# A change to a kernel

A Trainium2 kernel in Tile. Each change is traced through the code before it is run; then its result is given, and at the end why.

## The reference

~~~python
import jax, jax.numpy as jnp
from jax import lax
import numpy as np
D_MODEL = 1024
BATCH = 1
SEQ = 2048
DEPTH = 1
CHUNK = 64
HEAD_DIM = 64
N_HEADS_SB = 4
N_HEADS_CH = 8
CONV_CH = 256
CONV_WIDTH = 3
N_PREV_CHUNKS = 8
BAND = (N_PREV_CHUNKS + 1) * CHUNK
REL_CLIP = 128
Q_BLOCK = 128
D_SB = N_HEADS_SB * HEAD_DIM
D_CH = N_HEADS_CH * HEAD_DIM
D_MIX = D_SB + D_CH + CONV_CH
D_IN = 3 * D_SB + 3 * D_CH + 3 * CONV_CH
N_OUT_GROUPS = D_MIX // HEAD_DIM
D_FF = ((8 * D_MODEL // 3 + 255) // 256) * 256
EPS = 1e-6
kernel_name = "hybrid_stickbreak_chunkattn_shortconv_block"
def rmsnorm(x, w):
    xf = x.astype(jnp.float32)
    y = xf * lax.rsqrt(jnp.mean(xf * xf, axis=-1, keepdims=True) + EPS)
    return (y * w.astype(jnp.float32)).astype(x.dtype)
def group_rmsnorm(y, w):
    b, s, _ = y.shape
    yg = y.astype(jnp.float32).reshape(b, s, N_OUT_GROUPS, HEAD_DIM)
    yg = yg * lax.rsqrt(jnp.mean(yg * yg, axis=-1, keepdims=True) + EPS)
    return (yg.reshape(b, s, D_MIX) * w.astype(jnp.float32)).astype(y.dtype)
def to_heads(t):
    b, s, _ = t.shape
    return t.reshape(b, s, -1, HEAD_DIM).transpose(0, 2, 1, 3)
def from_heads(t):
    b, h, s, d = t.shape
    return t.transpose(0, 2, 1, 3).reshape(b, s, h * d)
def stick_breaking_attention(q, k, v):
    b, h, s, d = q.shape
    n = s // Q_BLOCK
    qb = (q.astype(jnp.float32) * (d ** -0.5)).reshape(b, h, n, Q_BLOCK, d)
    kb = k.astype(jnp.float32).reshape(b, h, n, Q_BLOCK, d)
    vb = v.astype(jnp.float32).reshape(b, h, n, Q_BLOCK, d)
    idx = jnp.arange(Q_BLOCK)
    after_mat = (idx[:, None] > idx[None, :]).astype(jnp.float32)
    diag_mask = idx[None, :] < idx[:, None]
    out = jnp.zeros((b, h, n, Q_BLOCK, d), jnp.float32)
    carry = jnp.zeros((b, h, n, Q_BLOCK), jnp.float32)
    for o in range(n):
        z = jnp.einsum('bhnqd,bhnkd->bhnqk', qb[:, :, o:], kb[:, :, :n - o])
        log_rest = jax.nn.log_sigmoid(-z)
        if o == 0:
            log_rest = jnp.where(diag_mask, log_rest, 0.0)
        after = jnp.einsum('bhnqj,js->bhnqs', log_rest, after_mat) + carry[:, :, o:, :, None]
        w = jnp.exp(jax.nn.log_sigmoid(z) + after)
        if o == 0:
            w = jnp.where(diag_mask, w, 0.0)
        out = out.at[:, :, o:].add(jnp.einsum('bhnqk,bhnkd->bhnqd', w, vb[:, :, :n - o]))
        carry = carry.at[:, :, o:].add(jnp.sum(log_rest, axis=-1))
    return out.reshape(b, h, s, d).astype(v.dtype)
def chunked_relpos_attention(q, k, v, rel_bias):
    b, h, s, d = q.shape
    nc = s // CHUNK
    pad = N_PREV_CHUNKS * CHUNK
    qc = (q.astype(jnp.float32) * (d ** -0.5)).reshape(b, h, nc, CHUNK, d)
    kpad = jnp.pad(k, ((0, 0), (0, 0), (pad, 0), (0, 0))).reshape(b, h, nc + N_PREV_CHUNKS, CHUNK, d)
    vpad = jnp.pad(v, ((0, 0), (0, 0), (pad, 0), (0, 0))).reshape(b, h, nc + N_PREV_CHUNKS, CHUNK, d)
    band_idx = jnp.arange(nc)[:, None] + jnp.arange(N_PREV_CHUNKS + 1)[None, :]
    kb = kpad[:, :, band_idx].reshape(b, h, nc, BAND, d).astype(jnp.float32)
    vb = vpad[:, :, band_idx].reshape(b, h, nc, BAND, d).astype(jnp.float32)
    scores = jnp.einsum('bhcqd,bhckd->bhcqk', qc, kb)
    p = jnp.arange(CHUNK)[:, None]
    m = jnp.arange(BAND)[None, :]
    rel = jnp.clip(N_PREV_CHUNKS * CHUNK + p - m, -REL_CLIP, REL_CLIP) + REL_CLIP
    bias = rel_bias.astype(jnp.float32)[:, rel]
    valid = jnp.repeat(band_idx >= N_PREV_CHUNKS, CHUNK, axis=1)
    scores = jnp.where(valid[None, None, :, None, :], scores + bias[None, :, None], -jnp.inf)
    probs = jax.nn.softmax(scores, axis=-1)
    out = jnp.einsum('bhcqk,bhckd->bhcqd', probs, vb)
    return out.reshape(b, h, s, d).astype(v.dtype)
def short_conv_mixer(gate_b, gate_c, xc, conv_w):
    hc = gate_c * xc
    y = lax.conv_general_dilated(
        hc, conv_w[:, None, :].astype(hc.dtype), window_strides=(1,),
        padding=[(CONV_WIDTH - 1, 0)], dimension_numbers=('NWC', 'WIO', 'NWC'),
        feature_group_count=CONV_CH)
    return gate_b * y
def swiglu(x, w_gate, w_up, w_down):
    return (jax.nn.silu(x @ w_gate) * (x @ w_up)) @ w_down
def setup_inputs(seed: int = 0) -> dict:
    key = jax.random.key(seed)
    ks = jax.random.split(key, 14)
    f32 = jnp.float32
    def gain(k, n):
        return 1.0 + 0.02 * jax.random.normal(k, (DEPTH, n), f32)
    return {
        "x": jax.random.normal(ks[0], (BATCH, SEQ, D_MODEL), f32),
        "attn_norm_w": gain(ks[1], D_MODEL),
        "w_in": jax.random.normal(ks[2], (DEPTH, D_MODEL, D_IN), f32) * D_MODEL ** -0.5,
        "q_norm_w": gain(ks[3], HEAD_DIM),
        "k_norm_w": gain(ks[4], HEAD_DIM),
        "rel_bias": 0.1 * jax.random.normal(ks[5], (DEPTH, N_HEADS_CH, 2 * REL_CLIP + 1), f32),
        "conv_w": jax.random.normal(ks[6], (DEPTH, CONV_WIDTH, CONV_CH), f32) * CONV_WIDTH ** -0.5,
        "out_norm_w": gain(ks[7], D_MIX),
        "w_out": jax.random.normal(ks[8], (DEPTH, D_MIX, D_MODEL), f32) * D_MIX ** -0.5,
        "ffn_norm_w": gain(ks[9], D_MODEL),
        "w_gate": jax.random.normal(ks[10], (DEPTH, D_MODEL, D_FF), f32) * D_MODEL ** -0.5,
        "w_up": jax.random.normal(ks[11], (DEPTH, D_MODEL, D_FF), f32) * D_MODEL ** -0.5,
        "w_down": jax.random.normal(ks[12], (DEPTH, D_FF, D_MODEL), f32) * D_FF ** -0.5,
    }
def reference(x, attn_norm_w, w_in, q_norm_w, k_norm_w, rel_bias, conv_w, out_norm_w,
              w_out, ffn_norm_w, w_gate, w_up, w_down):
    widths = [D_SB] * 3 + [D_CH] * 3 + [CONV_CH] * 3
    split_points = [int(v) for v in np.cumsum(widths)[:-1]]
    for l in range(DEPTH):
        h = rmsnorm(x, attn_norm_w[l])
        proj = h @ w_in[l]
        (q_a, k_a, v_a, q_b, k_b, v_b, g_b, g_c, x_c) = jnp.split(proj, split_points, axis=-1)
        y_sb = from_heads(stick_breaking_attention(to_heads(q_a), to_heads(k_a), to_heads(v_a)))
        qh = rmsnorm(to_heads(q_b), q_norm_w[l])
        kh = rmsnorm(to_heads(k_b), k_norm_w[l])
        y_ch = from_heads(chunked_relpos_attention(qh, kh, to_heads(v_b), rel_bias[l]))
        y_cv = short_conv_mixer(g_b, g_c, x_c, conv_w[l])
        y = group_rmsnorm(jnp.concatenate([y_sb, y_ch, y_cv], axis=-1), out_norm_w[l])
        x = x + y @ w_out[l]
        x = x + swiglu(rmsnorm(x, ffn_norm_w[l]), w_gate[l], w_up[l], w_down[l])
    return x
_drawn_inputs = setup_inputs
def setup_inputs(seed=0):
    import zlib
    import numpy as np
    out = dict(_drawn_inputs(seed))
    spreads = {}
    factors = {'q_norm_w': 4.525,
     'k_norm_w': 5.723,
     'out_norm_w': 3.726,
     'ffn_norm_w': 5.106,
     'rel_bias': 3.528}
    for name, (base, spread) in spreads.items():
        noise = np.random.default_rng([zlib.crc32(name.encode()), seed]).standard_normal(out[name].shape)
        drawn = base * np.exp(spread * noise) if base else spread * noise
        out[name] = __import__('jax').numpy.asarray(drawn.astype(out[name].dtype))
    for name, factor in factors.items():
        out[name] = (out[name] * factor).astype(out[name].dtype)
    return out
~~~

## The kernel

This version passes the check below. Parts that the changes do not touch are left out, as marked.

~~~python
from contextlib import ExitStack
from itertools import chain, islice
import concourse.bass as bass
import concourse.tile as tile
from concourse import mybir
from concourse._compat import with_exitstack
from concourse.masks import make_identity
F32 = mybir.dt.float32
F32R = mybir.dt.float32r
F16 = mybir.dt.float16
BF16 = mybir.dt.bfloat16
I32 = mybir.dt.int32
# ... lines 13 to 15 left out
D = 1024
KT = D // 128
HD = 64
EPS = 1e-6
NEG = -1e30
NEVER = -1e37
WSC = float(2 ** 14)
DOWN = float(2 ** -15)
GRP = 512
CW = 640
def run_all(steps):
    for _ in steps:
        pass
# ... lines 29 to 31 left out
def trunk(ctx: ExitStack, tc: tile.TileContext, x, anw, w_in, qnw, knw, biasx, conv_w, onw, w_out,
          fnw, w_gate, w_up, w_down, out):
    nc = tc.nc
    NTOK = x.shape[0]
    NB = NTOK // 128
# ... lines 37 to 40 left out
    HT = NTOK // 2
# ... lines 42 to 45 left out
    consts = ctx.enter_context(tc.tile_pool(name="consts", bufs=1))
    hp = ctx.enter_context(tc.tile_pool(name="hp", bufs=1))
    wp = ctx.enter_context(tc.tile_pool(name="wp", bufs=8))
    xp = ctx.enter_context(tc.tile_pool(name="xp", bufs=6))
    sp = ctx.enter_context(tc.tile_pool(name="sp", bufs=4))
    dp = ctx.enter_context(tc.tile_pool(name="dp", bufs=1, space=bass.MemoryType.DRAM))
    ps = ctx.enter_context(tc.tile_pool(name="ps", bufs=1, space=bass.MemoryType.PSUM))
    ident = consts.tile([128, 128], F32, name="ident")
# ... lines 54 to 66 left out
    qks = consts.tile([128, 3], F32, name="qks")
    halo = consts.tile([128, 2, 2], F32, name="halo")
    nc.vector.memset(halo, 0.0)
# ... lines 70 to 81 stand in the diff
        y = small(n, name + "y")
        t = small(n, name + "t")
        nc.vector.tensor_scalar(y.bitcast(I32), a.bitcast(I32), 1, None, op0=ALU.logical_shift_right)
        nc.vector.tensor_scalar(y.bitcast(I32), y.bitcast(I32), -1.0,
                                float(0x5F3759DF + 2 ** 30 - 2 ** 22), op0=ALU.mult, op1=ALU.add)
        for i in range(3):
            if n == 1:
                nc.vector.tensor_scalar(t, y, y, a, op0=ALU.mult, op1=ALU.mult)
            else:
                nc.vector.tensor_tensor(t, y, y, ALU.mult)
                nc.vector.tensor_tensor(t, t, a, ALU.mult)
            if i < 2:
                nc.vector.scalar_tensor_tensor(y, t, 1.5, y, op0=ALU.add, op1=ALU.mult)
            else:
                nc.vector.scalar_tensor_tensor(t, t, 0.5, y, op0=ALU.add, op1=ALU.mult)
                nc.vector.tensor_tensor(y, y, t, ALU.add)
        return y
# ... lines 99 to 105 left out
    def block(key):
        def cols(w, k, c, n):
# ... lines 108 to 119 left out
        ks = [slice(4 * i, 4 * i + 4) for i in range(2)]
# ... lines 121 to 127 left out
    wd = {}
    DS = {}
    INV = {}
    def descale(key, i):
        ds, one = DS[key]
        return ds[:, 0:1] if one else ds[:, i:i + 1]
# ... lines 134 to 162 stand in the diff
                    w = wp.tile([128, 2, D], F16, name="w16", tag="w16")
                    nc.sync.dma_start(w, t)
                    made.append(w)
# ... lines 166 to 180 stand in the diff
                                    op0=ALU.logical_shift_right)
            nc.vector.tensor_scalar(sc[:, :c].bitcast(I32), t[:, :c].bitcast(I32), -1.0, 204.0,
                                    op0=ALU.mult, op1=ALU.add)
            nc.vector.tensor_scalar(sc[:, :c].bitcast(I32), sc[:, :c].bitcast(I32), 23, None,
                                    op0=ALU.logical_shift_left)
# ... lines 186 to 216 stand in the diff
    def load_down(f, low):
        raw = wp.tile([128, D], F32, name="wr", tag="wr", bufs=4)
        nc.sync.dma_start(raw, w_down[f * 128:(f + 1) * 128, :])
        hi = wp.tile([128, D], F32R, name="wh", tag="w16")
        nc.scalar.copy(hi, raw)
        lo = wp.tile([128, D], F32R, name="wl", tag="w16")
        low.tensor_tensor(lo, raw, f32(hi), ALU.subtract)
        return hi, lo
    def hcols(g):
        return hp.tile([128, KT, GRP], F16, name=f"hh{g % len(HALVES[0])}"), \
            hp.tile([128, KT, GRP], F16, name=f"hl{g % len(HALVES[0])}")
# ... lines 228 to 242 stand in the diff
        gt = xp.tile([128, D], F32, name="gain", tag="gain", bufs=1)
        nc.sync.dma_start(gt, bass.AP(tensor=w.tensor, offset=w.offset, ap=[[0, 128], [1, D]]))
        if key not in GS:
            gs = consts.tile([128, 2], F32, name=f"gs{key}")
            m = small(1, "gm")
            nc.vector.tensor_reduce(m, gt, axis=AX.X, op=ALU.max, apply_absolute_value=True)
            nc.vector.tensor_scalar(m, m, 1e-30, None, op0=ALU.max)
            t = gs[:, 0:1].bitcast(I32)
            nc.vector.tensor_scalar(t, m.bitcast(I32), 23, None, op0=ALU.logical_shift_right)
            nc.vector.tensor_scalar(t, t, -1.0, float(2 * 127 + 9), op0=ALU.mult, op1=ALU.add)
            nc.vector.tensor_scalar(t, t, 23, None, op0=ALU.logical_shift_left)
            nc.vector.reciprocal(gs[:, 1:2], gs[:, 0:1])
            GS[key] = gs
            INV[key] = gs[:, 1:2]
        nc.vector.tensor_scalar(gt, gt, GS[key][:, 0:1], None, op0=ALU.mult)
# ... lines 258 to 272 stand in the diff
            nc.tensor.matmul(o, sh(k), ml(k), start=False, stop=False)
            nc.tensor.matmul(o, sl(k), mh(k), start=False, stop=(k == n - 1))
            yield cost
    VS = {}
    ZS = {}
# ... lines 278 to 283 left out
    def late_consts():
# ... lines 285 to 303 left out
        nc.vector.reciprocal(qks[:, 1:2], qks[:, 0:1])
        nc.vector.tensor_scalar(qks[:, 2:3], qks[:, 1:2], -1.0, None, op0=ALU.mult)
# ... lines 306 to 323 stand in the diff
                yield from self.ahead()
        def beside(self, steps):
            more = iter(()) if self.patient else self.ahead()
            self.patient = False
            for i, c in enumerate(steps):
                yield c
# ... lines 330 to 361 stand in the diff
            for t in range(0, 4, 2):
# ... lines 363 to 376 stand in the diff
        nc.scalar.activation(st[:, 0, :], src, AF.Copy, scale=scale)
        nc.vector.scalar_tensor_tensor(st[:, 1, :], src, scale, st[:, 0, :], op0=ALU.mult, op1=ALU.subtract)
        for part in range(2):
            nc.sync.dma_start(d[pair, half, part][:, c:c + GRP], st[:, part, :])
    def v_block(H, groups, W, c0, head0, prep=None):
# ... lines 382 to 387 left out
        def use(g, t, o):
            st = ap.tile([128, 2, 4, 2, HD], F16, name="vst", tag="vst")
            ov = o.rearrange("p (n d) -> p n d", d=HD)
            sv = st.rearrange("p b h a d -> p (b h) a d")
            nc.scalar.activation(sv[:, :, 0, :], ov, AF.Copy, scale=DOWN)
            nc.vector.scalar_tensor_tensor(sv[:, :, 1, :], ov, DOWN, sv[:, :, 0, :],
                                           op0=ALU.mult, op1=ALU.subtract)
            hf, c = where(g)
            b = c // 128 + t
            nc.sync.dma_start(vd[head0, hf][:, b:b + 2], st)
        yield from proj_N(H, groups, units, use, prep)
    def stick_qk(H, groups, W, pair):
        key = ("qk", pair)
        u = W.get(key)
        if pair not in ZS:
            zs = consts.tile([128, 2], F32, name=f"zs{pair}")
# ... lines 404 to 410 left out
    def chunk_qk(H, groups, W, pair):
# ... lines 412 to 414 left out
        def use(g, t, o):
# ... lines 416 to 425 left out
            if t == 2:
                nc.vector.tensor_scalar(a, a, -0.5 / HD, -0.5 * EPS, op0=ALU.mult, op1=ALU.add)
                r = rsqrt(a, 16, "qr")
                for b in (0, 2):
                    sv = qk[b].rearrange("p (n d) -> p n d", d=HD)
                    rb = r[:, 4 * b:4 * b + 8, None]
                    nc.gpsimd.tensor_tensor(sv, sv, rb.to_broadcast([128, 8, HD]), ALU.mult)
# ... lines 433 to 443 stand in the diff
        GB = {}
        def use_gc(g, o):
            gc = ap.tile([128, 520], F32, name="gc", tag="w2")
            nc.scalar.activation(gc[:, :512], o, AF.Copy, scale=descale(("cx", b), 0))
            HC[g] = gc
        def use_xc(g, o):
# ... lines 450 to 458 left out
            nc.vector.scalar_tensor_tensor(t1[:, :512], hc[:, 2:514], cw[:, b, 0:1], t1[:, :512],
                                           op0=ALU.mult, op1=ALU.add)
            GB[g] = t1
        def use_gb(g, o):
            t1 = GB[g]
            nc.vector.scalar_tensor_tensor(t1[:, :512], o, descale(("cb", b), 0), t1[:, :512],
# ... lines 465 to 493 stand in the diff
        n = len(vs)
        def high(i):
            nc.tensor.matmul(av, wh[:, i * 128:(i + 1) * 128], vs[i], start=first and i == 0,
                             stop=last and i == n - 1 > 0)
        high(0)
        for i, v in enumerate(vs):
            nc.tensor.matmul(av[:, :HD], wl[:, i * 128:(i + 1) * 128], v[:, 0, :], start=False,
                             stop=last and n == 1)
# ... lines 502 to 551 stand in the diff
            yield piece(b, n)
            b += n
# ... lines 554 to 585 stand in the diff
        more = 0 if half == 0 else (HT if stick else 512)
        K = ap.tile([128, HT + more], F16, name="k", tag="k")
        V = ap.tile([128, (HT + more) // 128, 2, HD], F16, name="v", tag="v")
        rows = slice(head % 2 * 64, head % 2 * 64 + 64)
        for j in range(2):
            at = slice(j * 64, j * 64 + 64)
# ... lines 592 to 603 left out
        for g in groups:
# ... lines 605 to 607 left out
            for j in range(2):
                src = qd[head // 2, half, j][rows, c:c + GRP]
                for i, q in enumerate((q1, q2)):
                    at = (i + j) % 2 * 64
                    nc.sync.dma_start(q[at:at + 64, :], src)
            for t in range(3, -1, -1):
                T = g * 4 + t
                cols = slice(t * 128, (t + 1) * 128)
                if stick:
# ... lines 617 to 625 stand in the diff
            nc.scalar.activation(sq, yt[:, i * 512:(i + 1) * 512], AF.Square)
            nc.vector.reduce_sum(a[:, 8 * i:8 * i + 8], sq.rearrange("p (n d) -> p n d", d=HD), axis=AX.X)
        nc.vector.tensor_scalar(a, a, -0.5 / HD, -0.5 * EPS, op0=ALU.mult, op1=ALU.add)
        r = rsqrt(a, 16, "yr")
        yv = yt.rearrange("p (n d) -> p n d", d=HD)
        nc.vector.tensor_tensor(yv, yv, r[:, :, None].to_broadcast([128, 16, HD]), ALU.mult)
# ... lines 632 to 650 stand in the diff
                    nc.vector.scalar_tensor_tensor(xs, o.rearrange("p (b c) -> p b c", b=2),
                                                   descale(("o", cb), 0), xs, op0=ALU.mult, op1=ALU.add)
                    for b in range(2):
                        nc.sync.dma_start(x1d[T + b][:, cc], xs[:, b, :])
                yield from proj_N(H, [g], units, use, prep if cb == 0 else None)
# ... lines 656 to 669 stand in the diff
    waiting = []
    clock = [0.0]
    done = set()
    def later(after, what):
        waiting.append((clock[0] + after, what))
        waiting.sort(key=lambda w: w[0])
    def fill():
        H = [{}, {}, {}]
        W = stream
        rows = [x_rows(H[0], HALVES[0]), x_rows(H[1], HALVES[1]), y_rows(H[2], HALVES[0])]
        for half, groups in enumerate(HALVES):
# ... lines 681 to 700 left out
    HALF = [("v", C_VA), ("qk", 0), ("qk", 1), ("cx", 0), ("cb", 0), ("v", C_VB), ("cqk", 0), ("cqk", 1),
            ("v", C_VB + 256), ("cqk", 2), ("cqk", 3), ("cx", 1), ("cb", 1)]
    OUT = [("o", cb) for cb in range(4)]
    FFN = [("gu", f) for f in range(NF)]
# ... lines 705 to 715 stand in the diff
        start = 3.6 * ng + 4 * unit
        whole = 3.6 * ng + 24 * unit
        src = fill()
        def run(upto):
            while clock[0] < upto:
                c = next(src, None)
                if c is None:
                    while waiting:
                        waiting.pop(0)[1]()
                    return False
                clock[0] += c
                while waiting and waiting[0][0] <= clock[0]:
                    waiting.pop(0)[1]()
            return True
        def count(half):
            bl = [NB - 4 * g - t for g in HALVES[half] for t in range(4)]
# ... lines 732 to 752 stand in the diff
            for head in range(12):
                need = (half, head // 2 if head < 4 else 2 + (head - 4) // 2)
                while need not in done:
                    run(clock[0] + 0.5)
                for p in attend(half, groups, head):
                    if origin is None:
# ... lines 759 to 781 stand in the diff
        X1 = {}
        H = HF[half]
        def product(u, g):
            steps = hidden(u, H[g])
# ... lines 786 to 790 left out
        def silu(f, o):
            sg = fp.tile([128, GRP], F32, name="sg", tag="sg", bufs=3)
# ... lines 793 to 801 left out
        def down(fs, G, W):
            for g in groups:
                for t in range(4):
# ... lines 805 to 811 stand in the diff
                            st, en = i == 0, i == len(fs) - 1
                            nc.tensor.matmul(o, gh[:, cs], wh[:, cc], start=st, stop=False)
                            nc.tensor.matmul(o, gh[:, cs], wl[:, cc], start=False, stop=False)
                            nc.tensor.matmul(o, gl[:, cs], wh[:, cc], start=False, stop=en)
# ... lines 816 to 820 left out
        ygain = []
        for fs in sets:
            G = {f: {} for f in fs}
            if half == 0 and prev is not None and blocks:
# ... lines 825 to 831 stand in the diff
                for g in groups:
                    run_all(frows[half].need(g, 2))
# ... lines 834 to 851 left out
        for g in groups:
            for t in range(4):
                T = g * 4 + t
                nc.sync.dma_start(out[T * 128:(T + 1) * 128, :], X1[T])
    ffn(0, HALVES[0])
    groups = HALVES[1]
    H = {}
    run_all(out_proj(H, groups, stream, y_rows(H, groups), frows[1]))
    ffn(1, groups)
def kernel(**inputs):
# ... lines 862 to 866 left out
    args = [nc.dram_tensor(n, a.shape, mybir.dt.from_np(a.dtype), kind="ExternalInput").ap()
            for n, a in arrays.items()]
    shape = arrays["in_x"].shape
    args.append(nc.dram_tensor("out_0", shape, F32, kind="ExternalOutput").ap())
# ... lines 871 to 886 left out
~~~

## The check

Each version is built for the chip and then run in the instruction-level simulator with its race detector on. The run must end, and the outputs must be finite and agree with the reference within bounds. A version can fail by a data race, a semaphore race, a deadlock, NaN or inf, wrong values, a read of memory that it has not written, or a refusal by the build. The simulator fills memory that was never written with NaN and refuses most reads of bytes that still belong to an earlier tile. Tile gives a tile its slot at its first write; tiles of one tag take their slots in the order in which the code first writes them, while other ready work may be reordered; a deadlock over slots is found when the kernel is built. The race detector takes semaphore waits and drains, with what follows from them, as order. Queue order serves between TensorE's matmuls and transposes, except in the row-tile case below; on another engine it does not order a compute instruction's write after an earlier compute instruction's read, whatever the distance. It also counts as data races, when nothing orders them, two engines on one PSUM bank and 32-partition quadrant, reads included; two matmuls from different row tiles of one tiling mode into one bank and quadrant; and two Pool instructions in which different Q7 cores both read or both write the same 16 partitions, the cores being counted from each operand's start partition. A wait on an engine's compute instruction covers its earlier compute instructions. Most reads of SBUF or PSUM bytes last written under another tensor's name are refused, padding included.

## Change 1, to the kernel above

~~~diff
--- before.py
+++ after.py
@@ -70,12 +70,45 @@
     ydr = [dp.tile([128, D], F32, name=f"ydr{t}") for t in range(NB)]
     x1d = [dp.tile([128, D], F32, name=f"x1d{t}") for t in range(NB)]
     ynd = [dp.tile([128, D], F32, name=f"ynd{t}") for t in range(NB)]
+    class Bank:
+        rings = {}
+        def __init__(self):
+            self.done = False
+            self.piece = running[0]
+            self.force = None
+        def read(self, what):
+            def once():
+                if not self.done:
+                    self.done = True
+                    what()
+            self.force = once
+            return once
+    running = [None]
+    def bank(name, bufs, cols=512):
+        ring = Bank.rings.setdefault(name, [])
+        if len(ring) == bufs:
+            old = ring.pop(0)
+            while not old.done:
+                old.force() if old.force is not None else advance(old.piece)
+        ring.append(Bank())
+        return ps.tile([128, cols], F32, name=name, tag=name, bufs=bufs), ring[-1]
     def acc():
-        return ps.tile([128, 512], F32, name="acc", tag="acc", bufs=2)
+        return bank("acc", 2)
     def sc1():
-        return ps.tile([128, 512], F32, name="sc", tag="sc", bufs=3)
+        return bank("sc", 3)
     def tpb():
-        return ps.tile([128, 512], F32, name="tp", tag="tp", bufs=2)
+        return bank("tp", 2)
+    def advance(p):
+        before, running[0] = running[0], p
+        wait = next(p[1], "over")
+        running[0] = before
+        if wait == "over":
+            line.remove(p)
+            traced[p[2]] -= 1
+        else:
+            p[0] = wait or 1
+    line = []
+    traced = [None, None]
     def small(n, name, dt=F32):
         return sp.tile([128, n], dt, name=name, tag=f"{name}{n}", bufs=4)
     def rsqrt(a, n, name):
@@ -134,29 +167,25 @@
     class Weights:
         def __init__(self, plan):
             self.plan = plan
-            self.raw, self.ready = {}, {}
+            self.raw, self.ready, self.steps = {}, {}, {}
             self.at = 0
+            self.paced = True
         def load(self, n):
-            if n >= len(self.plan) or n in self.raw or self.plan[n] in wd:
+            if n >= len(self.plan) or n in self.raw or n in self.ready or self.plan[n] in wd:
                 return
-            key = self.plan[n]
-            shape, one, gain, srcs = block(key)
-            ss = small(2, "ws", BF16)
+            shape, one, gain, srcs = block(self.plan[n])
             tiles = []
-            for i, unit in enumerate(srcs):
+            for unit in srcs:
                 raw = wp.tile([128, D], F32, name="wr", tag="wr", bufs=4)
                 rv = raw.rearrange(f"p ({shape[0]}) -> p {shape[0]}", **shape[1])
                 for put, src in unit:
                     nc.sync.dma_start(put(rv), src)
-                with nc.allow_low_precision(reason="a bound, to a factor of two"):
-                    nc.scalar.activation(junk(), raw, AF.Square, accum_out=ss[:, i:i + 1])
                 tiles.append(raw)
-            self.raw[n] = ss, tiles
+            self.raw[n] = tiles
         def split(self, n):
             if n >= len(self.plan) or n in self.ready:
                 return
             key = self.plan[n]
-            shape, one, gain, srcs = block(key)
             if key in wd and n not in self.raw:
                 made = []
                 for t in wd[key]:
@@ -166,15 +195,22 @@
                 self.ready[n] = made
                 return
             self.load(n)
-            ss, tiles = self.raw.pop(n)
+            shape, one, gain, srcs = block(key)
+            tiles = self.raw.pop(n)
+            self.ready[n] = made = []
             m = len(tiles)
-            o = tpb()
+            c = 1 if one else m
+            ss = small(2, "ws", BF16)
+            for i, raw in enumerate(tiles):
+                with nc.allow_low_precision(reason="a bound, to a factor of two"):
+                    nc.scalar.activation(junk(), raw, AF.Square, accum_out=ss[:, i:i + 1])
+            yield 3.0
+            o, bk = tpb()
             if one:
                 for i in range(m):
                     nc.tensor.matmul(o[:, 0:1], ones, ss[:, i:i + 1], start=i == 0, stop=i == m - 1)
             else:
                 nc.tensor.matmul(o[:, 0:m], ones, ss[:, 0:m], start=True, stop=True)
-            c = 1 if one else m
             t = small(2, "wt")
             sc = small(2, "wsc")
             nc.vector.tensor_scalar(t[:, :c].bitcast(I32), o[:, :c].bitcast(I32), 24, None,
@@ -186,31 +222,37 @@
             ds = consts.tile([128, 2], F32, name=f"ds{len(DS)}")
             nc.vector.reciprocal(ds[:, :c], sc[:, :c])
             nc.vector.tensor_scalar(ds[:, :c], ds[:, :c], INV[gain], None, op0=ALU.mult)
+            bk.done = True
             DS[key] = ds, one
-            made = []
+            wd[key] = [dp.tile([128, 2, D], F16, name=f"wd{len(wd)}_{i}") for i in range(m)]
             for i, raw in enumerate(tiles):
+                yield 1.5
                 w = wp.tile([128, 2, D], F16, name="w16", tag="w16")
                 nc.scalar.activation(raw, raw, AF.Copy, scale=sc[:, 0:1] if one else sc[:, i:i + 1])
                 nc.scalar.copy(w[:, 0, :], raw)
                 nc.gpsimd.tensor_tensor(w[:, 1, :], raw, w[:, 0, :], ALU.subtract)
+                nc.sync.dma_start(wd[key][i], w)
                 made.append(w)
-            wd[key] = [dp.tile([128, 2, D], F16, name=f"wd{len(wd)}_{i}") for i in range(m)]
-            for w, t in zip(made, wd[key]):
-                nc.sync.dma_start(t, w)
-            self.ready[n] = made
-        def ahead(self):
-            self.split(self.at)
-            self.load(self.at + 1)
+        def start(self, n, after=0.0):
+            self.steps[n] = self.split(n)
+            if self.paced:
+                later(after, lambda: self.more(n))
+            else:
+                run_all(self.steps[n])
+        def more(self, n):
+            after = next(self.steps[n], None)
+            if after is not None:
+                later(after, lambda: self.more(n))
         def get(self, key):
             n = self.at
             assert self.plan[n] == key, (key, self.plan[n])
             self.at += 1
-            self.split(n)
+            if n not in self.steps:
+                self.steps[n] = self.split(n)
+            run_all(self.steps[n])
             self.load(n + 1)
-            if n:
-                self.ahead()
-            else:
-                later(6.0, self.ahead)
+            self.start(n + 1, 2.0)
+            self.load(n + 2)
             shape = SH_T if block(key)[0] is SH_T else SH_N
             v = f"p ({shape[0]}) -> p {shape[0]}"
             return [tuple(w[:, j, :].rearrange(v, **shape[1]) for j in range(2)) for w in self.ready.pop(n)]
@@ -228,15 +270,17 @@
     def to_T(xn, hh, hl, t):
         cs = slice(t * 128, (t + 1) * 128)
         for i in range(2):
-            p = sc1()
+            p, bk = sc1()
             ks = slice(4 * i, 4 * i + 4)
             for k in range(4):
                 c = (4 * i + k) * 128
                 nc.tensor.transpose(p[:, k * 128:(k + 1) * 128], xn[:, c:c + 128], ident)
-            pk = p.rearrange("p (k c) -> p k c", k=4)
-            nc.scalar.copy(hh[:, ks, cs], pk)
-            nc.vector.tensor_tensor(hl[:, ks, cs], pk, hh[:, ks, cs], ALU.subtract)
+            def parts(pk=p.rearrange("p (k c) -> p k c", k=4), ks=ks):
+                nc.scalar.copy(hh[:, ks, cs], pk)
+                nc.vector.tensor_tensor(hl[:, ks, cs], pk, hh[:, ks, cs], ALU.subtract)
+            parts = bk.read(parts)
             yield 0.45
+            parts()
     GS = {}
     def gain_row(key):
         w = {"a": anw, "o": onw, "f": fnw}[key]
@@ -258,15 +302,16 @@
         return gt
     def junk():
         return xp.tile([128, D], BF16, name="junk", tag="junk", bufs=1)
-    def rms_rows(xt, gain, xo=None):
-        xo = xt if xo is None else xo
-        ss = small(1, "ss")
-        nc.scalar.activation(junk(), xt, AF.Square, accum_out=ss)
-        a = small(1, "sa")
-        nc.vector.tensor_scalar(a, ss, -0.5 / D, -0.5 * EPS, op0=ALU.mult, op1=ALU.add)
-        r = rsqrt(a, 1, "rr")
-        nc.vector.scalar_tensor_tensor(xo, xt, r, gain, op0=ALU.mult, op1=ALU.mult)
-        return xo
+    def rms_rows(tiles, gain):
+        a = small(2, "sa")
+        for i, xt in enumerate(tiles):
+            nc.scalar.activation(junk(), xt, AF.Square, accum_out=a[:, i:i + 1])
+        yield 0.0
+        nc.vector.tensor_scalar(a, a, -0.5 / D, -0.5 * EPS, op0=ALU.mult, op1=ALU.add)
+        r = rsqrt(a, 2, "rr")
+        for i, xt in enumerate(tiles):
+            nc.vector.scalar_tensor_tensor(xt, xt, r[:, i:i + 1], gain, op0=ALU.mult, op1=ALU.mult)
+        yield 0.0
     def mm3(o, sh, sl, mh, ml, n, cost=0.65):
         for k in range(n):
             nc.tensor.matmul(o, sh(k), mh(k), start=(k == 0), stop=False)
@@ -306,18 +351,29 @@
         for b in range(2):
             nc.sync.dma_start(cw[:, b, :], conv_w[:, b * 128:(b + 1) * 128].rearrange("t p -> p t"))
     class Rows:
-        def __init__(self, H, groups, make):
-            self.H, self.make = H, make
+        def __init__(self, H, groups, fetch, norm=None):
+            self.H, self.fetch, self.norm = H, fetch, norm
             self.todo = [(g, t) for g in groups for t in (0, 2)]
             self.made = set()
+            self.got = {}
             self.patient = False
+        def get(self, g, t):
+            if (g, t) not in self.got:
+                self.got[g, t] = [self.fetch(g, b) for b in (t, t + 1)]
+            return self.got[g, t]
         def ahead(self):
             if self.todo:
                 g, t = self.todo.pop(0)
                 if t == 0:
                     self.H[g] = hcols(g)
-                for b in (t, t + 1):
-                    yield from to_T(self.make(g, b), *self.H[g], b)
+                tiles = self.get(g, t)
+                if t == 0:
+                    self.get(g, 2)
+                if self.norm is not None:
+                    yield from self.norm(tiles)
+                for b, xt in zip((t, t + 1), tiles):
+                    yield from to_T(xt, *self.H[g], b)
+                del self.got[g, t]
                 self.made.add((g, t))
         def need(self, g, t):
             while (g, t) not in self.made:
@@ -330,32 +386,41 @@
                 if i % 4 == 3:
                     yield from islice(more, 1)
             yield from more
+    def normed(key):
+        gain = []
+        def norm(tiles):
+            if not gain:
+                gain.append(gain_row(key))
+            yield from rms_rows(tiles, gain[0])
+        return norm
     def x_rows(H, groups):
-        gain = []
-        def make(g, b):
+        def fetch(g, b):
             xt = xp.tile([128, D], F32, name="xt", tag="xt")
             r0 = g * GRP + b * 128
             nc.sync.dma_start(xt, x[r0:r0 + 128, :])
-            if not gain:
-                gain.append(gain_row("a"))
-            return rms_rows(xt, gain[0])
-        return Rows(H, groups, make)
+            return xt
+        return Rows(H, groups, fetch, normed("a"))
     def y_rows(H, groups):
-        def make(g, b):
+        def fetch(g, b):
             yt = xp.tile([128, D], F32, name="yt", tag="xt")
             nc.sync.dma_start(yt, ynd[g * 4 + b])
             return yt
-        return Rows(H, groups, make)
+        return Rows(H, groups, fetch)
+    def behind(what):
+        if stream.paced:
+            later(0.8, what)
+        else:
+            what()
     def proj_T(H, groups, u, use, between=None):
         wh, wl = u
         for g in groups:
             hh, hl = H[g]
             if between is not None and g == groups[-1]:
                 yield from between()
-            o = acc()
+            o, bk = acc()
             yield from mm3(o, lambda k: wh[:, k, :], lambda k: wl[:, k, :], lambda k: hh[:, k, :],
                            lambda k: hl[:, k, :], KT)
-            use(g, o)
+            behind(bk.read(lambda g=g, o=o: use(g, o)))
     def proj_N(H, groups, units, use, prep=None):
         for g in groups:
             hh, hl = H.get(g, (None, None))
@@ -363,14 +428,14 @@
                 if prep is not None:
                     yield from prep.need(g, t)
                     hh, hl = H[g]
-                o = acc()
+                o, bk = acc()
                 steps = chain.from_iterable(
                     mm3(o[:, s * 256:(s + 1) * 256], lambda k, cs=cs: hh[:, k, cs],
                         lambda k, cs=cs: hl[:, k, cs], lambda k: units[k // 4][0][:, k % 4],
                         lambda k: units[k // 4][1][:, k % 4], KT, 0.33)
                     for s, cs in ((s, slice((t + s) * 128, (t + s + 1) * 128)) for s in range(2)))
                 yield from prep.beside(steps) if prep is not None else steps
-                use(g, t, o)
+                behind(bk.read(lambda g=g, t=t, o=o: use(g, t, o)))
     def put_parts(src, pair, g, d, scale):
         half, c = where(g)
         st = ap.tile([128, 2, 520], F16, name="st", tag="w2")[:, :, :GRP]
@@ -433,11 +498,12 @@
                 for w in range(2):
                     later(9.0 + 4.0 * w, lambda w=w, both=dict(qk): finish(g, w, both))
         def finish(g, w, both):
-            tp = tpb()
+            tp, bk = tpb()
             for b in range(4):
                 src = both[b // 2 * 2][:, (b % 2) * 256 + w * 128:(b % 2) * 256 + w * 128 + 128]
                 nc.tensor.transpose(tp[:, b * 128:(b + 1) * 128], src, ident)
             put_parts(tp, 2 + pair, g, (qd, kd)[w], nw[:, w:w + 1])
+            bk.done = True
         yield from proj_N(H, groups, units, use)
     def conv_block(H, groups, W, b, between=None):
         HC = {}
@@ -465,29 +531,36 @@
                                            op0=ALU.mult, op1=ALU.mult)
             later(3.0, lambda: finish(g, t1))
         def finish(g, t1):
-            tp = tpb()
+            tp, bk = tpb()
             for i in range(4):
                 nc.tensor.transpose(tp[:, i * 128:(i + 1) * 128], t1[:, i * 128:(i + 1) * 128], ident)
             yc = ap.tile([128, 520], F32, name="yc", tag="w2")
             nc.scalar.copy(yc[:, :512], tp)
+            bk.done = True
             for i in range(4):
                 nc.sync.dma_start(ydr[g * 4 + i][:, 768 + 128 * b:896 + 128 * b], yc[:, i * 128:(i + 1) * 128])
         u = W.get(("cx", b))
         yield from proj_T(H, groups, u[0], use_gc)
         yield from proj_T(H, groups, u[1], use_xc)
         yield from proj_T(H, groups, W.get(("cb", b))[0], use_gb, between)
-    def transposed(src, n):
+    def turned(src, n):
         wh = ap.tile([128, CW], F16, name="wth", tag="wth")
         wl = ap.tile([128, CW], F16, name="wtl", tag="wtl")
-        for b0, b1 in ([(0, 3), (3, 5)] if n == 5 else [(0, n)]):
-            tp = tpb()
+        parts = [(0, 3), (3, 5)] if n == 5 else [(0, n)]
+        tps = []
+        for b0, b1 in parts:
+            tps.append(tpb())
+            for b in range(b0, b1):
+                nc.tensor.transpose(tps[-1][0][:, (b - b0) * 128:(b - b0 + 1) * 128],
+                                    src[:, b * 128:(b + 1) * 128], ident)
+        yield
+        for (tp, bk), (b0, b1) in zip(tps, parts):
+            nc.scalar.activation(wh[:, b0 * 128:b1 * 128], tp[:, :(b1 - b0) * 128], AF.Copy, scale=WSC)
+        yield
+        for (tp, bk), (b0, b1) in zip(tps, parts):
+            bk.done = True
             s = slice(b0 * 128, b1 * 128)
-            c = slice(0, (b1 - b0) * 128)
-            for b in range(b0, b1):
-                nc.tensor.transpose(tp[:, (b - b0) * 128:(b - b0 + 1) * 128],
-                                    src[:, b * 128:(b + 1) * 128], ident)
-            nc.scalar.activation(wh[:, s], tp[:, c], AF.Copy, scale=WSC)
-            nc.vector.scalar_tensor_tensor(wl[:, s], tp[:, c], WSC, wh[:, s], op0=ALU.mult,
+            nc.vector.scalar_tensor_tensor(wl[:, s], tp[:, :(b1 - b0) * 128], WSC, wh[:, s], op0=ALU.mult,
                                            op1=ALU.subtract)
         return wh, wl
     def weighted(av, wh, wl, vs, first, last):
@@ -502,50 +575,55 @@
         for i in range(1, n):
             high(i)
     def put_y(T, head, av, f):
+        av, bk = av
+        yield
+        bk.done = True
         u = ap.tile([128, 2 * HD], F32, name="yu", tag="yu")
         nc.scalar.activation(u, av, AF.Copy, scale=f)
+        yield
         nc.gpsimd.tensor_tensor(u[:, :HD], u[:, :HD], u[:, HD:], ALU.add)
         nc.sync.dma_start(ydr[T][:, head * HD:(head + 1) * HD], u[:, :HD])
     def scores(Q, cols, K, k0, n, diagonal=False):
         q1, q2 = Q
-        z = sc1()
+        z, bk = sc1()
         kc = K[:, k0:k0 + n]
         nc.tensor.matmul(z[:, :n], q1[:, cols], kc, start=True, stop=False)
         if diagonal:
             nc.tensor.matmul(z[:, :128], identb, never, start=False, stop=False)
         nc.tensor.matmul(z[:, :n], q2[:, cols], kc, start=False, stop=True)
-        return z[:, :n]
+        return z[:, :n], bk
     def open_av():
-        return ps.tile([128, 2 * HD], F32, name="av", tag="av", bufs=1)
+        return bank("av", 1, 2 * HD)
     def stick_tile(T, head, K, k0, Q, V, cols):
         state = {}
         def piece(b, n):
             N = n * 128
-            r = {}
-            def front():
-                z = scores(Q, cols, K, (b - k0) * 128, N, b == T)
+            def steps():
+                z, bk = scores(Q, cols, K, (b - k0) * 128, N, b == T)
+                yield
+                bk.done = True
                 be = ap.tile([128, CW], F32, name="be", tag="be")
                 if b == T:
                     state["re"] = ap.tile([128, NB * 128 + 8], F32, name="re", tag="re")
                     nc.gpsimd.memset(state["re"][:, 0:1], 1.0)
                 e = state["re"][:, (b - T) * 128:(b - T) * 128 + N + 1]
                 re = e[:, 1:N + 1]
-                r["w"] = be
+                nc.scalar.activation(re, z, AF.Sigmoid, scale=ZS[head // 2][:, 1:2])
                 nc.scalar.activation(be[:, :N], z, AF.Sigmoid, scale=ZS[head // 2][:, 0:1])
-                nc.scalar.activation(re, z, AF.Sigmoid, scale=ZS[head // 2][:, 1:2])
+                yield
                 nc.vector.tensor_tensor_scan(re, re, zero.to_broadcast([128, N]),
                                              1.0 if b == T else e[:, 0:1], ALU.mult, ALU.add)
                 MUL.tensor_tensor(be[:, 0:N], be[:, 0:N], e[:, 0:N], ALU.mult)
-            def mid():
-                r["T"] = transposed(r["w"], n)
-            def back():
+                yield 5
+                w = yield from turned(be, n)
+                yield 5
                 if b == T:
                     state["av"] = open_av()
                 av = state["av"]
-                weighted(av, *r["T"], [V[:, b + i - k0] for i in range(n)], b == T, b + n == NB)
+                weighted(av[0], *w, [V[:, b + i - k0] for i in range(n)], b == T, b + n == NB)
                 if b + n == NB:
-                    put_y(T, head, av, VS[head])
-            return front, mid, back, n
+                    yield from put_y(T, head, av, VS[head])
+            return steps(), n
         b = T
         while b < NB:
             n = min(4, NB - b)
@@ -554,32 +632,34 @@
     def chunk_tile(T, head, K, k0, Q, V, cols, bias):
         n = min(5, NB - T)
         c0 = (T - k0) * 128
-        r = {}
-        def front():
+        def steps():
             s = ap.tile([128, CW], F32, name="s", tag="be")
             parts = [(0, 320), (320, 320)] if n == 5 else [(0, n * 128)]
             m = small(2, "m")
-            for i, (a, w) in enumerate(parts):
-                z = scores(Q, cols, K, c0 + a, w)
+            zs = [scores(Q, cols, K, c0 + a, w) for a, w in parts]
+            yield
+            for i, ((z, bk), (a, w)) in enumerate(zip(zs, parts)):
+                bk.done = True
                 nc.vector.tensor_tensor_reduce(s[:, a:a + w], z, bias[:, a:a + w], 1.0, NEG, ALU.add,
                                                ALU.max, m[:, i:i + 1])
             nm = small(1, "nm")
             other = m[:, 1:2] if len(parts) == 2 else m[:, 0:1]
             nc.vector.tensor_scalar(nm, m[:, 0:1], other, qks[:, 2:3], op0=ALU.max, op1=ALU.mult)
+            yield
             tot = small(1, "tot")
             nc.scalar.activation(s[:, :n * 128], s[:, :n * 128], AF.Exp, bias=nm, scale=qks[:, 1:2],
                                  accum_out=tot)
+            yield 2
             f = small(1, "f")
             nc.vector.reciprocal(f, tot)
             nc.vector.tensor_tensor(f, f, VS[head], ALU.mult)
-            r["s"], r["f"] = s, f
-        def mid():
-            r["T"] = transposed(r["s"], n)
-        def back():
+            yield 3
+            w = yield from turned(s, n)
+            yield 5
             av = open_av()
-            weighted(av, *r["T"], [V[:, T + b - k0] for b in range(n)], True, True)
-            put_y(T, head, av, r["f"])
-        yield front, mid, back, n
+            weighted(av[0], *w, [V[:, T + b - k0] for b in range(n)], True, True)
+            yield from put_y(T, head, av, f)
+        yield steps(), n
     def attend(half, groups, head):
         k0 = min(groups) * 4
         stick = head < 4
@@ -617,9 +697,11 @@
                     yield from stick_tile(T, head, K, k0, (q1, q2), V, cols)
                 else:
                     yield from chunk_tile(T, head, K, k0, (q1, q2), V, cols, bias)
-    def y_norm(T, gain, tmp):
+    def y_fetch(T):
         yt = xp.tile([128, D], F32, name="yt", tag="xt")
         nc.sync.dma_start(yt, ydr[T])
+        return yt
+    def y_norm(T, yt, gain, tmp):
         a = small(16, "ya")
         for i in range(2):
             sq = tmp()[:, :512]
@@ -632,19 +714,21 @@
         nc.gpsimd.tensor_tensor(yt, yt, gain, ALU.mult)
         nc.sync.dma_start(ynd[T], yt)
     def y_norms(half):
-        assert traced[half], half
+        assert traced[half] == 0, (half, traced)
         groups = HALVES[half]
         gain = gain_row("o")
         for i, g in enumerate(groups):
             for t in range(4):
-                later(6.0 * (4 * i + t), lambda T=g * 4 + t: y_norm(
-                    T, gain, lambda: ap.tile([128, 520], F32, name="ysq", tag="w2")))
+                def start(T=g * 4 + t):
+                    yt = y_fetch(T)
+                    later(5.0, lambda: y_norm(T, yt, gain, lambda: ap.tile([128, 520], F32, name="ysq", tag="w2")))
+                later(6.0 * (4 * i + t), start)
     def out_proj(H, groups, W, prep, rows):
         for g in groups:
             for cb in range(4):
                 cc = slice(cb * 256, (cb + 1) * 256)
                 units = W.get(("o", cb))
-                def use(g, t, o):
+                def use(g, t, o, cb=cb, cc=cc):
                     xs = xp.tile([128, 2, 256], F32, name="xs", tag="xs", bufs=2)
                     T = g * 4 + t
                     nc.sync.dma_start(xs, x[T * 128:T * 128 + 256, cc].rearrange("(b p) c -> p b c", p=128))
@@ -656,14 +740,11 @@
                 if g == groups[-1] and cb in (1, 2) and len(groups) > 1:
                     yield from rows.ahead()
     def ffn_rows(H, groups):
-        gain = []
-        def make(g, b):
+        def fetch(g, b):
             xt = xp.tile([128, D], F32, name="xf", tag="xt")
             last_row[where(g)[0]] = nc.sync.dma_start(xt, x1d[g * 4 + b])
-            if not gain:
-                gain.append(gain_row("f"))
-            return rms_rows(xt, gain[0])
-        return Rows(H, groups, make)
+            return xt
+        return Rows(H, groups, fetch, normed("f"))
     HF = [{}, {}]
     last_row = [None, None]
     frows = [ffn_rows(HF[i], groups) for i, groups in enumerate(HALVES)]
@@ -705,11 +786,11 @@
     stream = Weights(HALF * 2 + OUT * len(HALVES[0]) + FFN + OUT * len(HALVES[1]) + FFN)
     def hidden(u, h):
         (wh, wl), (hh, hl) = u, h
-        o = acc()
+        o, bk = acc()
+        bk.done = True
         yield from mm3(o, lambda k: wh[:, k, :], lambda k: wl[:, k, :], lambda k: hh[:, k, :],
                        lambda k: hl[:, k, :], KT)
         return o
-    traced = [False, False]
     def weave():
         ng = len(HALVES[0])
         unit = 5.2 * ng
@@ -732,21 +813,21 @@
             return (4 * sum((b + 3) // 4 for b in bl) + 8 * len(bl),
                     4 * sum(bl) + 8 * sum(min(5, b) for b in bl))
         ends = [whole + start + 8.0, 2 * whole + 11.6 * unit / 1.4]
-        line = []
-        LAG1, LAG2 = 3, 5
         BLK = 0.5
-        def stage(i, gap):
-            for j, lag in ((1, LAG1), (2, LAG2), (0, 0)):
-                if 0 <= i - lag < len(line) and line[i - lag] is not None:
-                    line[i - lag][j]()
-                    if j == 2:
-                        line[i - lag] = None
-                        traced[0] = traced[0] or i - lag == first_half - 1
-                run(clock[0] + gap / 3)
-        i = 0
-        first_half = count(0)[0]
+        def beat(gap):
+            for p in list(line):
+                p[0] -= 1
+                if p[0] == 0:
+                    advance(p)
+            run(clock[0] + gap / 3)
+        def stage(p, half, gap):
+            beat(gap)
+            beat(gap)
+            line.append([1, p, half])
+            beat(gap)
         for half, groups in enumerate(HALVES):
             pieces, blocks = count(half)
+            traced[half] = pieces
             origin = None
             spent = 0.0
             at = 0
@@ -759,23 +840,19 @@
                         origin = clock[0]
                         step = (ends[half] - origin + BLK * blocks) / pieces
                     at += 1
-                    spent += BLK * p[3]
-                    gap = max(0.0, origin + at * step - spent - clock[0])
-                    line.append(p)
-                    stage(i, gap)
-                    i += 1
-        for _ in range(LAG2):
-            stage(i, 1.0)
-            i += 1
-        traced[1] = True
+                    spent += BLK * p[1]
+                    stage(p[0], half, max(0.0, origin + at * step - spent - clock[0]))
+        while line:
+            beat(1.0)
         run(1e9)
+        stream.paced = False
     with tc.tile_pool(name="ap", bufs=1) as ap0:
         class _Pool:
             BUFS = dict(k=2, q=4, be=5, re=2, w2=8, wth=3, wtl=3, v=2, vst=1, yu=2, bias=2)
             def tile(self, shape, dt, name, tag):
                 return ap0.tile(shape, dt, name=name, tag=tag, bufs=self.BUFS[tag])
         ap = _Pool()
-        with tc.manual_schedule(engines={mybir.EngineType.PE}):
+        with tc.manual_schedule(engines={mybir.EngineType.PE, mybir.EngineType.DVE, mybir.EngineType.Activation}):
             weave()
     fp = ctx.enter_context(tc.tile_pool(name="fp", bufs=1))
     def ffn(half, groups):
@@ -805,7 +882,8 @@
                     cs = slice(t * 128, (t + 1) * 128)
                     for c in range(2):
                         cc = slice(c * 512, (c + 1) * 512)
-                        o = sc1()
+                        o, bk = sc1()
+                        bk.done = True
                         for i, f in enumerate(fs):
                             gh, gl = G[f][g]
                             wh, wl = W[f]
@@ -825,7 +903,7 @@
                 T = blocks.pop(0)
                 if not ygain:
                     ygain.append(gain_row("o"))
-                y_norm(T, ygain[0], lambda: fp.tile([128, GRP], F32, name="ysq", tag="sg", bufs=3))
+                y_norm(T, y_fetch(T), ygain[0], lambda: fp.tile([128, GRP], F32, name="ysq", tag="sg", bufs=3))
             if prev is None:
                 u, v = [stream.get(("gu", f)) for f in fs]
                 gate = {}
~~~

### Trace

1. The hunks, in order.
 - `Bank`/`bank`/`advance`: bookkeeping for the PSUM tags acc (2), sc (3), tp (2) and av (1), `line`, and `traced=[None, None]`.
 - `Weights`: `split` becomes a generator, paced by `later`; it uses tags wr (4), w16 (8), ws/wt/wsc, and the wd DRAM tiles.
 - `to_T`: the two reads of an sc bank move behind a yield.
 - `rms_rows`: works on pairs, tags sa2 and rry2/rrt2.
 - `Rows`: prefetches xt tiles (6 slots). `fetch` functions and `normed` replace the `make` functions.
 - `proj_T`/`proj_N`: `use` runs 0.8 later through `behind`.
 - `finish`, `turned`, `put_y`, the tiles: bank flags and beats; tags be 5, wth/wtl 3, yu 2, f1 4.
 - `y_norms`: fetch first, normalise 5.0 later; `out_proj` binds cb and cc.
 - `weave`: three beats per piece. DVE and Activation join PE in `manual_schedule`.
 - `hidden`, `down`, ffn: bank pairs with `done` set.

2. PSUM space. One bank per tile: 2+3+2+1 = 8 banks, as before. av is 128 columns padded to a bank. The space is full but not exceeded.

3. Can `bank` hand out a slot whose old reader is not yet traced? The ring pops its oldest entry and loops on `while not old.done`. Work outside a piece has `piece` None, so it needs `force`. In `to_T`, no yield lies between `sc1()` and `bk.read(parts)`. `split` and both `finish` functions set `bk.done` before yielding. `proj` yields through `mm3` before `bk.read`, but the fill is serial. With two acc slots, the third allocation pops a bank whose `read` was already set. `advance(None)` is therefore not reached. `once()` prevents a double read.

4. Can a piece be advanced while it is executing? `turned` with n = 5 takes two tp banks: the first pops X, leaving [Y, new1], and the second pops Y. Neither belongs to the caller. `scores` twice in a chunk uses 2 of 3 sc slots. Forcing another piece past its sc, tp or av read opens no bank on the way. No re-entry follows.

5. Beats of a piece: scores 1, be or max 2, scan or exp 3, f at 5 (`yield 2`), transposes 8, wh 9, wl 10, weighted 15, av read 16, yu add 17. A new piece enters every 3 beats, and `list(line)` runs older pieces first. With DVE and Activation in traced order, a slot whose last reader is traced too late would be a cycle.
 - be: live 2 to 8 (a chunk's s also to 8); at most three or four of 5.
 - wth: written at 9, 12, 15, 18; the fourth needs the read at 15. wtl: 10 to 15, fourth write at 19. Force can bring a piece forward by 1 beat (sc) plus up to 2 (tp), so the fourth wth is at 16 or later.
 - f1: written at 5, 8, 11, 14, 17; the fifth needs the Activation read at 16. An sc force gives 16 at the earliest, where the older piece runs first. Tight, but ordered.
 - m, nm, tot: live a beat or two, 4 slots.
 - re (2): last read on beat 3 of the tile's last piece, before a third tile's beat 2.
 - V (2): its last read lags about 5 pieces; a head has at least 8.

6. av across a multi-piece stick tile. Its `piece` is the first piece, which ends after its own `weighted`. If the next tile opened av before `put_y` resumed, `advance(old.piece)` would reach `line.remove(p)` on a removed entry and raise. The next open stands at beat 18 against done at 16. It needs a gain of 3: an sc force by three newer sc banks within a beat, and both tp beats too. Only `to_T` bursts can force sc. With NB = 16, ng = 2 and unit = 10.4, whole is 256.8 and ends are 313.6 and about 600. The first half has 48 stick and 64 chunk pieces, the second 112 and 64. The row bursts come near 257, when the first half is in chunk heads, and after about 513, when the second half's stick heads are, on this pacing, traced. The three gains do not line up on these numbers.

7. The gain tag has one slot. `gain_row("o")` is a DVE reader of a new tile. A later DVE read of the old "a" gain would be a cycle under manual DVE. `y_norms(0)` asserts `traced[half] == 0`, so it comes after about 313, while the second half's x rows are made in its first block from about 257. Those readers are earlier. The "f" gain starts at the last group's cb 1, after the first half's y rows were normalised.

8. `Weights`. `get(n)` finishes split n, then loads n+1 and n+2: at two units each that is 4 wr tiles, equal to bufs, with raw n already traced as read. In `weave` w16 holds n and n+1, 4 of 8. `self.ready[n]` is the list `made`, filled in place, and `run_all` completes it before `ready.pop(n)`. Is wd named before its DMA? Another use of the same key lies 4 or 13 entries on, after completion. `INV["a"]` and `INV["f"]` are first made in `norm`, reached on the first step of `ahead`; for "gu", the `rows.ahead()` after cb 1 precedes the get at cb 3 that starts that split. A leftover `more(n)` meets an exhausted generator and stops.

9. `rms_rows`: both `accum_out` columns of `a` are written before `tensor_scalar` reads them. rsqrt with n = 2 takes the two `tensor_tensor` path and computes the same y*y*a. `r[:, i:i+1]` is a legal [P,1] scalar.

10. Prefetch against xt's 6 slots: one `Rows` holds 4, and `y_fetch` holds one (5.0 < 6.0). Both together make 5. frows' fetch of x1d for groups[0] happens at the last group's cb 1, long past the 0.8 delay of its `use`. y_rows' fetch of ynd now comes earlier, and the ynd write 5.0 later (last at 42 + 5 = 47 after the call). The lines that call `y_norms` and fill `done` are left out, so that margin cannot be formed.

11. Delayed `use`. `out_proj` rebinds cb and cc per loop, now fixed by defaults. `conv_block` keeps HC and GB per group, and callbacks fire in time order, the oldest bank first when forced. `proj` passes g, t and o as defaults. Leftovers drain in `while waiting` before `run` returns False.

12. hh/hl reuse: the next half's first group is written in `between` before the last group's matmuls, when groups[0]'s readers are already traced. `made` is added only after `parts()`. ACT and DVE do not wait on a PE read traced later there.

13. `hidden` and `down` set `done` at once. They run after weave, where Tile's own tracking orders bank reads and reuse, and the flag is bookkeeping only.

14. Weighing. No certain fault appears. The riskiest new accesses are f1's fifth write against the Activation read at beat 16, closed by `for p in list(line)` running older pieces first, and the av slot, closed by the three-beat spacing. Remaining risk is a slot cycle under the three manual engines, or an unseen timing for ynd or qd. The forecast is a pass.

Verdict before the run: it passes the check (chance of passing: 70 in 100).

### Result

The version passed the check. It also gave the right result on a Trainium2 chip.

## Why change 1 passed

A near version produced NaN or inf:

~~~text
NonfiniteError: x1d10_125 has 32768 nan elements, 25%
~~~

From that version to this one:

~~~diff
--- before.py
+++ after.py
@@ -729,5 +729,5 @@
                 cc = slice(cb * 256, (cb + 1) * 256)
                 units = W.get(("o", cb))
-                def use(g, t, o):
+                def use(g, t, o, cb=cb, cc=cc):
                     xs = xp.tile([128, 2, 256], F32, name="xs", tag="xs", bufs=2)
                     T = g * 4 + t
~~~

The easiest place to break is `out_proj`. `proj_N` no longer calls `use` at once: while `stream.paced` holds, `behind` puts it in `later(0.8, what)`. After the unit `t` = 2 of cb 0, `proj_N` ends and the `for cb` loop rebinds `cb` and `cc` before the clock moves. `def use(g, t, o, cb=cb, cc=cc)` fixes both values when the function is made, so x's columns, `descale(("o", cb), 0)` and the store into `x1d[T + b][:, cc]` stay with their own block.

The near version lacks only those defaults. Its cb 0 result for `t` = 2 is stored in the columns of cb 1. In the first half's last group nothing later rebinds `cb` to 0, so columns 0 to 255 of those rows are never written. The message fits: 128 × 256 = 32768 elements, 25% of a 128 × 1024 tile, and `x1d10` is g = 2, t = 2, b = 0. That group 2 comes last in its half is likely, since `HALVES` is not printed. In an earlier group the columns would be filled with another block's values, finite but wrong. The rule is Python's late binding of closures, read from the code. The NaN fill comes from the checker.

The trace in hindsight. The forecast was right. Step 11 decided it: "`out_proj` rebinds cb and cc per loop, now fixed by defaults".

Step 6 is false where it has the second half's stick heads traced by "about 513". With ends 313.6 and 599.8, 176 pieces and 720 blocks, the step is 3.67, and 112 pieces less 0.5 × 400 end near 525.

Step 8 is false in "4 or 13 entries on": a `gu` key recurs 22 + 8 = 30 entries later, taking 22 for `NF`. The conclusion there holds.

Step 10 rested on left-out lines for the ynd margin, and step 7 partly on unseen group order. The passing build and run settle the doubted slot cycles and the ynd and qd timing for this input.

To carry over. When a callback that used to run at once is deferred, check every loop variable that it reads by closure, and see whether the loop rebinds it before the callback fires.
